# A change to a kernel

A Trainium2 kernel in Tile. Each change is traced through the code before it is run; then its result is given, and at the end why.

## The inputs

From the reference program:

~~~python
D_MODEL = 1024
BATCH = 1
SEQ = 512
DEPTH = 1
GRID_W = 64
CTX_LEN = 256
CONV_DIM = D_MODEL
CONV_WIDTH = 31
MLSTM_HEADS = 4
MLSTM_DIM = 2 * D_MODEL
MLSTM_HEAD_DIM = MLSTM_DIM // MLSTM_HEADS
QK_CONV_WIDTH = 5
CHUNK = 128
D_FF = 4 * D_MODEL
N_MOD = 6
EPS = 1e-6
M_INIT = -1e30
IN_SIZES = (CONV_DIM, CONV_DIM, MLSTM_DIM, MLSTM_DIM, MLSTM_DIM, MLSTM_DIM, 4 * MLSTM_HEADS, D_MODEL, D_MODEL)
IN_DIM = sum(IN_SIZES)
IN_SPLITS = tuple(sum(IN_SIZES[:i + 1]) for i in range(len(IN_SIZES) - 1))
kernel_name = 'hybrid_conformer_mlstm_prefix_dit'
_first_inputs = setup_inputs
_narrow_inputs = setup_inputs
~~~

The reference program's inputs, by name, type and shape:

~~~text
x: float32 [1, 512, 1024]
c: float32 [1, 1024]
ctx: float32 [1, 256, 1024]
c_ctx: float32 [1024]
w_mod: float32 [1, 1024, 6144]
b_mod: float32 [1, 6144]
norm1_g: float32 [1, 1024]
w_in: float32 [1, 1024, 12304]
mlstm_gate_b: float32 [1, 16]
qk_conv_w: float32 [1, 5, 4096]
conv_dw_w: float32 [1, 31, 1024]
conv_ln_g: float32 [1, 1024]
conv_ln_b: float32 [1, 1024]
w_conv_out: float32 [1, 1024, 1024]
mlstm_norm_g: float32 [1, 2048]
w_mlstm_out: float32 [1, 2048, 1024]
w_out: float32 [1, 1024, 1024]
norm2_g: float32 [1, 1024]
w_ff1: float32 [1, 1024, 4096]
w_ff2: float32 [1, 4096, 1024]
final_g: float32 [1024]
~~~

## The kernel

This version passes the check below. Parts that the changes do not touch are left out, as marked.

~~~python
from collections import deque
from contextlib import ExitStack
import concourse.bass as bass
from concourse import mybir
from concourse._compat import with_exitstack
from concourse.masks import make_identity
F32 = mybir.dt.float32
F32R = mybir.dt.float32r
AF = mybir.ActivationFunctionType
ALU = mybir.AluOpType
P = 128
D = 1024
KT = D // P
T = 512
C = 256
TOK = C + T
NT = T // P
H = 4
HD = 512
FF = 4096
NFF = FF // P
NS = 6
NX = 3
NE = 3
NWM = 4
LOWP = 800
EPS = 1e-6
NEG = -1e30
KS = HD ** -0.5
O_BM = 0
O_G1 = O_BM + 48
O_G2 = O_G1 + KT
O_LG = O_G2 + KT
O_LB = O_LG + KT
O_MG = O_LB + KT
O_GB = O_MG + 16
O_QK = O_GB + 1
O_DW = O_QK + 32 * 5
NCOL = O_DW + KT * 31
@with_exitstack
def block(ctx, tc, a, out):
    nc = tc.nc
    mm = nc.tensor.matmul
    cst = ctx.enter_context(tc.tile_pool(name="cst", bufs=1))
    wp = ctx.enter_context(tc.tile_pool(name="wp", bufs=4))
    hp = ctx.enter_context(tc.tile_pool(name="hp", bufs=8))
    dr = ctx.enter_context(tc.tile_pool(name="dr", bufs=1, space=bass.MemoryType.DRAM))
    col = cst.tile([P, NCOL], F32, name="col")
    ident = cst.tile([P, P], F32, name="ident")
    make_identity(nc, ident)
    ones = cst.tile([P, P], F32, name="ones")
    nc.gpsimd.memset(ones, 1.0)
    nhalf = cst.tile([P, 8], F32, name="nhalf")
    nc.gpsimd.memset(nhalf, -0.5)
    epsc = cst.tile([P, 1], F32, name="epsc")
    nc.gpsimd.memset(epsc, EPS)
    modc = cst.tile([P, 6, KT], F32, name="modc")
    affc = cst.tile([P, KT], F32, name="affc")
    zm = cst.tile([P, 8, 64], F32, name="zm")
    lns = [cst.tile([P, T], F32, name=f"lns{i}") for i in range(2)]
    def ccol(o, n=1):
        return col[:, o:o + n]
    def rstd_(dst, ms, n):
        nc.gpsimd.tensor_scalar(out=dst, in0=ms, scalar1=1.0, scalar2=EPS, op0=ALU.mult, op1=ALU.add)
        nc.gpsimd.tensor_tensor(out=dst, in0=dst, in1=nhalf[:, :n], op=ALU.pow)
    def rstd2(sq):
        nc.gpsimd.tensor_scalar(out=sq[:, 2:3], in0=sq[:, 0:1], scalar1=sq[:, 1:2], scalar2=EPS, op0=ALU.add, op1=ALU.add)
        nc.gpsimd.tensor_tensor(out=sq[:, 3:4], in0=sq[:, 2:3], in1=nhalf[:, :1], op=ALU.pow)
    def wraw(nm="wraw"):
        return wp.tile([P, D], F32, tag="wraw", name=nm, bufs=3)
    wlast = [None]
    mlast = [None]
    def wpiece(src, shape, scale=None, pin=lambda e, f: f()):
        k, n = shape
        raw = wraw()
        hi = wp.tile([P, D], F32R, tag="whi", name="whi")
        lo = wp.tile([P, D], F32R, tag="wlo", name="wlo")
        s = slice(0, k * n)
        nc.sync.dma_start(out=raw[:, s], in_=src)
        if scale is not None:
            nc.vector.tensor_tensor(out=raw, in0=raw, in1=scale, op=ALU.mult)
        pin("act", lambda: nc.scalar.copy(out=hi[:, s], in_=raw[:, s]))
        wlast[0] = pin("dve", lambda: nc.vector.tensor_tensor(out=lo[:, s], in0=raw[:, s], in1=hi[:, s].bitcast(F32),
                                                              op=ALU.subtract))
        return (hi[:, s].rearrange("p (k n) -> p k n", k=k), lo[:, s].rearrange("p (k n) -> p k n", k=k))
    def mm3(dst, l, r, start, stop):
        mm(dst, lhsT=l[0], rhs=r[0], start=start, stop=False)
        mm(dst, lhsT=l[0], rhs=r[1], start=False, stop=False)
        mlast[0] = mm(dst, lhsT=l[1], rhs=r[0], start=False, stop=stop)
    def split(hi, lo, src):
        nc.scalar.copy(out=hi, in_=src)
        return nc.vector.tensor_tensor(out=lo, in0=src, in1=hi.bitcast(F32), op=ALU.subtract)
    hT = [hp.tile([P, 2, TOK], F32R, tag="h", name=f"hT{k}") for k in range(KT)]
    def hsl(k, lo_, n):
        return hT[k][:, 0, lo_:lo_ + n], hT[k][:, 1, lo_:lo_ + n]
    def projT(dst, w, base, width):
        o = 0
        while o < width:
            n = min(512, width - o)
            for k in range(KT):
                mm3(dst[:, o:o + n], (w[0][:, k, :], w[1][:, k, :]), hsl(k, base + o, n), k == 0, k == KT - 1)
            o += n
    def projN(dsts, w, kp, base):
        for t, dst in enumerate(dsts):
            for kk in range(2):
                k = 2 * kp + kk
                mm3(dst, hsl(k, base + t * P, P), (w[0][:, kk, :], w[1][:, kk, :]), k == 0, k == KT - 1)
    cdr = dr.tile([KT, P, T], F32, name="cdr")
    hd = dr.tile([16, P, T], F32, name="hd")
    Hd = dr.tile([64, TOK], F32, name="Hd")
    sd = dr.tile([NS + NX + NE, P, T], F32, name="sd")
    queue = deque()
    def pump(n):
        while n > 0 and queue:
            queue.popleft()()
            n -= 1
    with ExitStack() as hs:
        hq2 = hs.enter_context(tc.tile_pool(name="hq2", bufs=2))
        hqa = hs.enter_context(tc.tile_pool(name="hqa", bufs=1))
        hq = hs.enter_context(tc.tile_pool(name="hq", bufs=1))
        p0s = ExitStack()
        p0 = p0s.enter_context(tc.tile_pool(name="p0", bufs=1))
        p0b = p0s.enter_context(tc.tile_pool(name="p0b", bufs=2))
        ps = ctx.enter_context(tc.tile_pool(name="ps", bufs=4, space=bass.MemoryType.PSUM))
        def bank(nm):
            return ps.tile([P, 512], F32, tag="b", name=nm, bufs=4)
        def bank_a(nm):
            return ps.tile([P, 512], F32, tag="a", name=nm, bufs=4)
        def crow(src, nm):
            r_ = p0.tile([P, D], F32, name=nm)
            nc.sync.dma_start(out=r_[0:1, :], in_=src)
            for n in range(2):
                nn = slice(n * 512, (n + 1) * 512)
                pc = bank("pcr")
                mm(pc, lhsT=ones[0:1, :], rhs=r_[0:1, nn], start=True, stop=True)
                slu = nc.scalar.activation(out=r_[:, nn], in_=pc, func=AF.Silu)
            return r_, slu
        pins = {}
        def pin(e, f):
            if e in pins:
                with tc.issue_after(pins[e].ins):
                    pins[e] = f()
            else:
                pins[e] = f()
            return pins[e]
        cL, pins["act"] = crow(a["c"][0:1, :], "cL")
        ssq = p0.tile([P, 6], F32, name="ssq")
        rs = p0.tile([P, 6], F32, name="rs")
        def xload(t):
            xt = p0.tile([P, D], F32, name=f"xt{t}")
            src = a["ctx"][t * P:(t + 1) * P, :] if t < 2 else a["x"][(t - 2) * P:(t - 1) * P, :]
            nc.sync.dma_start(out=xt, in_=src)
            return xt
        def xstat(t, xt, dve=False):
            junk = p0.tile([P, D], F32, tag=f"jnk{int(dve)}", name="junk")
            acc = ssq[:, t:t + 1]
            if dve:
                pin("dve", lambda: nc.vector.scalar_tensor_tensor(out=junk, in0=xt, scalar=1.0 / D, in1=xt, op0=ALU.mult,
                                                                  op1=ALU.mult, accum_out=acc))
            else:
                pin("act", lambda: nc.scalar.activation(out=junk, in_=xt, func=AF.Square, scale=1.0 / 32.0, accum_out=acc))
            rstd_(rs[:, t:t + 1], ssq[:, t:t + 1], 1)
        def xscale(t, xt, n):
            return nc.vector.tensor_scalar(out=xt[:, :n], in0=xt[:, :n], scalar1=rs[:, t:t + 1], scalar2=None,
                                           op0=ALU.mult)
        m1 = p0.tile([P, 2, KT, 2], F32, name="m1")
        def modload(j, parts=(1, 0)):
            r = {}
            for s in parts:
                raw = p0.tile([P, D], F32, tag="wm", name="wm", bufs=NWM)
                nc.sync.dma_start(out=raw, in_=a["wmt"][s, j])
                r[s] = raw
            return r
        def moddot1(j, c, cv, raw, s):
            return nc.vector.scalar_tensor_tensor(out=raw, in0=raw, scalar=1.0, in1=cv, op0=ALU.mult, op1=ALU.mult,
                                                  accum_out=m1[:, c, j, s:s + 1])
        def moddot(j, c, cv, raws=None):
            raws = raws or modload(j)
            for s in (1, 0):
                moddot1(j, c, cv, raws[s], s)
            modaff(j, c)
        def modaff(j, c):
            for s in (1, 0):
                nc.vector.tensor_scalar(out=m1[:, c, j, s:s + 1], in0=m1[:, c, j, s:s + 1],
                                        scalar1=ccol(O_BM + s * KT + j), scalar2=None, op0=ALU.add)
            return nc.vector.tensor_scalar(out=m1[:, c, j, 1:2], in0=m1[:, c, j, 1:2], scalar1=1.0,
                                           scalar2=ccol(O_G1 + j), op0=ALU.add, op1=ALU.mult)
        def hmake(j, c, pt, tl, o, p=lambda e, f: f()):
            n = len(tl) * P
            for i, xt in enumerate(tl):
                p("pe", lambda: nc.tensor.transpose(pt[:, i * P:(i + 1) * P], xt[:, j * P:(j + 1) * P], ident))
            hf = p0b.tile([P, T], F32, tag="hf", name="hf")
            hi, lo = hT[j][:, 0, o:o + n], hT[j][:, 1, o:o + n]
            p("act", lambda: nc.scalar.activation(out=hf[:, :n], in_=pt[:, :n], func=AF.Identity,
                                                  scale=m1[:, c, j, 1:2], bias=m1[:, c, j, 0:1]))
            p("act", lambda: nc.scalar.copy(out=hi, in_=hf[:, :n]))
            p("dve", lambda: nc.vector.tensor_tensor(out=lo, in0=hf[:, :n], in1=hi.bitcast(F32), op=ALU.subtract))
        xl = [xload(t + 2) for t in range(NT)]
        nc.sync.dma_start(out=col, in_=a["col"])
        raw0 = modload(0)
        for t in range(NT):
            xstat(t + 2, xl[t], t % 2 == 1)
        for t in range(NT - 1):
            pin("dve", lambda: xscale(t + 2, xl[t], 3 * P))
        pin("dve", lambda: moddot1(0, 0, cL, raw0[1], 1))
        pin("dve", lambda: xscale(NT + 1, xl[NT - 1], 3 * P))
        pin("dve", lambda: moddot1(0, 0, cL, raw0[0], 0))
        pin("dve", lambda: modaff(0, 0))
        sacc = [(bank_a if i < 4 else bank)("sacc") for i in range(NS)]
        off = lambda e, f: f()
        def products(j, w, rng):
            for i in rng:
                mm3(sacc[i], (w[0][:, i, :], w[1][:, i, :]), hsl(j, C, T), j == 0, j == KT - 1)
            pins["pe"] = mlast[0]
        def xrest(t):
            x_ = xl[t][:, 3 * P:]
            pin("act", lambda: nc.scalar.activation(out=x_, in_=x_, func=AF.Copy, scale=rs[:, t + 2:t + 3]))
        wn = wpiece(a["was"][0], (NS, P), pin=pin)
        hmake(0, 0, bank("pt"), xl, C, pin)
        for j in range(KT):
            w = wn
            if j < KT - 1:
                wn = wpiece(a["was"][j + 1], (NS, P), pin=off if j else pin)
                moddot(j + 1, 0, cL)
            if j == 0:
# ... lines 226 to 228 left out
            if j < KT - 1:
                hmake(j + 1, 0, bank("pt"), xl, C, (lambda e, f: pin(e, f) if e == "pe" else f()) if j else pin)
            if j == 0:
                xrest(2)
                xrest(3)
            products(j, w, range(NS // 2, NS))
        xc = [xload(t) for t in range(2)]
        for t in range(2):
            junk = p0.tile([P, D], F32, tag="jnk0", name="junk")
            nc.scalar.activation(out=junk, in_=xc[t], func=AF.Square, scale=1.0 / 32.0, accum_out=ssq[:, t:t + 1])
            rstd_(rs[:, t:t + 1], ssq[:, t:t + 1], 1)
            xscale(t, xc[t], D)
        cC, _ = crow(a["cc"][0:1, :], "cC")
        for i in range(NS):
            so = p0b.tile([P, T], F32, tag="hf", name="so")
            nc.scalar.activation(out=so, in_=sacc[i], func=AF.Sigmoid)
            nc.sync.dma_start(out=sd[i], in_=so)
        side = deque()
        def tick():
            if side:
                side.popleft()()
        def ctxpart(j):
            moddot(j, 1, cC)
            hmake(j, 1, bank("ptc"), xc, 0)
        for j in range(KT):
            side.append(lambda j=j: ctxpart(j))
        pools = {}
        def gates():
            with tc.tile_pool(name="p1", bufs=1) as p1:
                w = wpiece(a["wg"], (KT, P))
                Gc, Gl = bank_a("Gc"), bank_a("Gl")
                projT(Gc, w, 0, C)
                projT(Gl, w, C, T)
                msk = p1.tile([64, TOK], F32, name="msk")
                nc.sync.dma_start(out=msk, in_=a["msk"])
                one64 = p1.tile([64, TOK], F32, name="one64")
                nc.gpsimd.memset(one64, 1.0)
                Gs = p1.tile([P, TOK], F32, name="Gs")
                for r in range(4):
                    R = slice(32 * r, 32 * r + 32)
                    st = slice(None, None, -1) if r % 2 else slice(None)
                    gb = col[R, O_GB:O_GB + 1]
                    nc.scalar.activation(out=Gs[R, 0:C][:, st], in_=Gc[R, 0:C], func=AF.Identity, bias=gb)
                    nc.scalar.activation(out=Gs[R, C:TOK][:, st], in_=Gl[R, :], func=AF.Identity, bias=gb)
                zi = p1.tile([64, TOK], F32, name="zi")
                nc.scalar.copy(out=zi, in_=Gs[64:128, :])
                zf = Gs[0:64, :]
                L = p1.tile([64, TOK], F32, name="L")
                nc.vector.scalar_tensor_tensor(out=L, in0=zf, scalar=-1.0, in1=zf, op0=ALU.mult, op1=ALU.min)
                nc.scalar.activation(out=L, in_=L, func=AF.Exp)
                nc.scalar.activation(out=L, in_=L, func=AF.Ln, bias=ones[0:64, 0:1])
                nc.vector.scalar_tensor_tensor(out=L, in0=zf, scalar=0.0, in1=L, op0=ALU.min, op1=ALU.subtract)
                LM = p1.tile([64, TOK], F32, name="LM")
                nc.vector.tensor_tensor(out=LM, in0=L, in1=msk, op=ALU.mult)
                Fr = p1.tile([64, TOK], F32, name="Fr")
                Qp = p1.tile([64, TOK + 2], F32, name="Qp")
                Mx = p1.tile([64, TOK], F32, name="Mx")
                nc.gpsimd.memset(Qp, 0.0)
                nc.vector.tensor_tensor_scan(out=Mx, data0=L, data1=zi, initial=NEG, op0=ALU.add, op1=ALU.max)
                nc.vector.tensor_tensor_scan(out=Fr, data0=one64, data1=LM, initial=0.0, op0=ALU.mult, op1=ALU.add)
                nc.vector.tensor_tensor(out=LM, in0=L, in1=LM, op=ALU.subtract)
                nc.vector.tensor_tensor_scan(out=Qp[:, 1:TOK + 1][:, ::-1], data0=one64, data1=LM[:, ::-1],
                                             initial=0.0, op0=ALU.mult, op1=ALU.add)
                nc.vector.tensor_tensor(out=zi, in0=zi, in1=Fr, op=ALU.subtract)
                Hs = p1.tile([64, TOK], F32, name="Hs")
                Z = p1.tile([64, 2, T], F32, name="Z")
# ... lines 295 to 299 left out
                def finish():
                    pz = bank("pz")
                    for i in range(8):
                        nc.tensor.transpose(pz[:, i * 64:(i + 1) * 64], Z[:, i // 4, (i % 4) * P:(i % 4 + 1) * P],
                                            ident[0:64, 0:64])
                    nc.scalar.copy(out=zm.rearrange("p a b -> p (a b)"), in_=pz)
                return finish, p1
        def qk_tile(h, i, which, hi, lo):
            f = (16 if which == "k" else 0) + 4 * h + i
            w = wpiece(a["wqk"][f], (KT, P))
            raw = hq2.tile([P, 774], F32, tag="craw", name="craw")
            acc = hq2.tile([P, 770], F32, tag="cacc", name="cacc")
# ... lines 312 to 337 left out
        def glu_steps(j):
            up = hq2.tile([P, 8, 94], F32, tag="up", name="up")
            u = up[:, :, 15:79]
            def step(s):
                w = wpiece(a["wglu"][s, j], (KT, P))
                pg = bank("pg")
                projT(pg, w, C, T)
                pv = pg.rearrange("p (r c) -> p r c", r=8)
                if s:
                    nc.gpsimd.memset(up[:, :, 0:15], 0.0)
                    nc.gpsimd.memset(up[:, :, 79:94], 0.0)
                    nc.scalar.activation(out=u, in_=pv, func=AF.Sigmoid)
                else:
                    nc.vector.tensor_tensor(out=u, in0=pv, in1=u, op=ALU.mult)
                    conv31(j, up)
                tick()
            return [lambda: step(1), lambda: step(0)]
        def glu_tile(j):
            for st in glu_steps(j):
                st()
        def conv31(j, up):
            acc = hqa.tile([P, T], F32, tag="ca", name="ca", bufs=2)
            accv = acc.rearrange("p (r c) -> p r c", r=8)
            def tap(d):
                w_ = ccol(O_DW + 31 * j + d)
                if d == 0:
                    nc.scalar.activation(out=accv, in_=up[:, :, 0:64], func=AF.Copy, scale=w_)
                else:
                    nc.vector.scalar_tensor_tensor(out=accv, in0=up[:, :, d:d + 64], scalar=w_, in1=accv,
                                                   op0=ALU.mult, op1=ALU.add)
# ... lines 368 to 371 left out
        ln = {"m0": hqa.tile([P, T], F32, name="lnm0"), "s1": lns[0], "s2": lns[1]}
        def lnstat(j, acc, sq):
            if j == 0:
                pm0 = bank("pm0")
# ... lines 376 to 386 left out
        def lnfinish():
            mu, rv = ln["s1"], ln["s2"]
            p1_, p2_ = bank("ps1"), bank("ps2")
            mm(p1_, lhsT=ones, rhs=ln["s1"], start=True, stop=True)
            mm(p2_, lhsT=ones, rhs=ln["s2"], start=True, stop=True)
            nc.scalar.activation(out=mu, in_=p1_, func=AF.Copy, scale=1.0 / D)
            sq = hq2.tile([P, T], F32, tag="cacc", name="sq")
            nc.scalar.activation(out=sq, in_=mu, func=AF.Square)
            nc.vector.scalar_tensor_tensor(out=rv, in0=p2_, scalar=1.0 / D, in1=sq, op0=ALU.mult, op1=ALU.subtract)
            nc.vector.tensor_scalar(out=rv, in0=rv, scalar1=0.0, scalar2=None, op0=ALU.max)
            nc.scalar.activation(out=rv, in_=rv, func=AF.Sqrt, bias=epsc)
            nc.vector.reciprocal(out=rv, in_=rv)
        def ab_early(i):
            w = wpiece(a["wab"][i - NS], (KT, P))
            pg = bank("pab")
            projT(pg, w, C, T)
            so = hq2.tile([P, T], F32, tag="cacc", name="so")
            nc.scalar.activation(out=so, in_=pg, func=AF.Sigmoid)
            nc.sync.dma_start(out=sd[i], in_=so)
            tick()
        def k_proj(h):
            khi = pools["kv"].tile([P, 4, TOK], F32R, tag="kvh", name="khi")
            klo = pools["kv"].tile([P, 4, TOK], F32R, tag="kvl", name="klo")
            for i in range(4):
                qk_tile(h, i, "k", khi, klo)
            return khi, klo
        def q_proj(h):
            qhi = hq.tile([P, 4, T], F32R, tag="qh", name="qhi")
            qlo = hq.tile([P, 4, T], F32R, tag="ql", name="qlo")
            for i in range(4):
                qk_tile(h, i, "q", qhi, qlo)
            return qhi, qlo
        def p5_steps(h):
            sg = hq.tile([P, NT, HD], F32, tag="sg", name="sg")
            acc = []
            def step(kp):
                if kp == 0:
                    acc.extend(bank("p5") for _ in range(NT))
                projN(acc, wpiece(a["wp5"][h, kp], (2, HD)), kp, C)
                if kp == 3:
                    for t in range(NT):
                        nc.scalar.copy(out=sg[:, t, :], in_=acc[t])
            return sg, deque([lambda kp=kp: step(kp) for kp in range(4)])
        def attend(h, he, he2, khi, klo, qhi, qlo, more, mid):
            sg, p5 = p5_steps(h)
            def scores(t):
                sp = bank_a("spc"), bank_a("spl")
                tt = slice(t * P, (t + 1) * P)
                for x_, (o, n) in enumerate(((0, C), (C, T))):
                    for i in range(4):
                        mm3(sp[x_][:, :n], (qhi[:, i, tt], qlo[:, i, tt]),
                            (khi[:, i, o:o + n], klo[:, i, o:o + n]), i == 0, i == 3)
                return sp
# ... lines 440 to 443 left out
            for t in range(NT):
# ... lines 445 to 454 left out
                den = he2.tile([P, 4], F32, tag="den", name="den")
                E = []
                for d in range(2):
                    r = 32 * d + 4 * t + h
                    e = pools["E"].tile([P, TOK], F32, tag=f"E{d}", name=f"E{d}")
                    if d == 0:
                        nc.sync.dma_start(out=e[:, :dg + P], in_=Hd[r:r + 1, :dg + P].to_broadcast([P, dg + P]))
                    else:
                        nc.sync.dma_start(out=e[:, :C], in_=Hd[r:r + 1, T:TOK].to_broadcast([P, C]))
                        nc.sync.dma_start(out=e[:, dg:], in_=Hd[r:r + 1, t * P:T].to_broadcast([P, TOK - dg]))
                    sgn = 1 - 2 * d
                    nc.gpsimd.affine_select(out=e[:, dg:dg + P], in_=e[:, dg:dg + P], pattern=[[-sgn, P]],
                                            compare_op=ALU.is_ge, fill=NEG, base=0, channel_multiplier=sgn)
                    for o, n in ((0, dg + P),) if d == 0 else rng[1]:
                        nc.scalar.activation(out=e[:, o:o + n], in_=e[:, o:o + n], func=AF.Exp, bias=zm[:, t, r:r + 1])
                    for n_, (o, n) in enumerate(rng[d]):
                        nc.vector.scalar_tensor_tensor(out=e[:, o:o + n], in0=sp[n_][:, o - C * n_:o - C * n_ + n], scalar=KS,
                                                       in1=e[:, o:o + n], op0=ALU.mult, op1=ALU.mult,
                                                       accum_out=den[:, 2 * d + n_:2 * d + n_ + 1])
                    E.append(e)
                nc.vector.tensor_tensor(out=den[:, 0:3:2], in0=den[:, 0:3:2], in1=den[:, 1:4:2], op=ALU.add)
                dn = he2.tile([P, 2], F32, tag="dn", name="dn")
                nc.vector.scalar_tensor_tensor(out=dn, in0=den[:, 0:3:2], scalar=-1.0, in1=den[:, 0:3:2],
                                               op0=ALU.mult, op1=ALU.max)
                r = 4 * t + h
                nc.vector.tensor_tensor(out=dn, in0=dn, in1=zm[:, 4 + t, r:r + 33:32], op=ALU.max)
                nc.vector.reciprocal(out=dn, in_=dn)
                pm_ = he.tile([P, TOK], F32, tag="pm_", name="pm_")
                nc.vector.tensor_scalar(out=pm_[:, :dg + P], in0=E[0][:, :dg + P], scalar1=dn[:, 0:1],
                                        scalar2=None, op0=ALU.mult)
                for o, n in ((0, C), (dg, P)):
                    nc.vector.scalar_tensor_tensor(out=pm_[:, o:o + n], in0=E[1][:, o:o + n], scalar=dn[:, 1:2],
                                                   in1=pm_[:, o:o + n], op0=ALU.mult, op1=ALU.add)
                if t < NT - 1:
                    nc.vector.tensor_scalar(out=pm_[:, dg + P:], in0=E[1][:, dg + P:], scalar1=dn[:, 1:2],
                                            scalar2=None, op0=ALU.mult)
                if t < 2:
                    pth = he.tile([P, 6, P], F32R, tag=f"pth{t}", name="pth")
                    ptl = he.tile([P, 6, P], F32R, tag=f"ptl{t}", name="ptl")
                else:
                    if t == 2:
                        pth2 = hq.tile([P, 2, 6, P], F32R, tag="qh", name="pth2")
                        ptl2 = hq.tile([P, 2, 6, P], F32R, tag="ql", name="ptl2")
                    pth, ptl = pth2[:, t - 2], ptl2[:, t - 2]
                for hf in range(2):
                    tp = bank("tp")
                    for j in range(3):
                        jj = 3 * hf + j
                        nc.tensor.transpose(tp[:, j * P:(j + 1) * P], pm_[:, jj * P:(jj + 1) * P], ident)
                    js = slice(3 * hf, 3 * hf + 3)
                    split(pth[:, js, :], ptl[:, js, :], tp[:, :384].rearrange("p (j t) -> p j t", j=3))
                Ps.append((pth, ptl))
            pump(9)
            nc.scalar.activation(out=sg, in_=sg, func=AF.Sigmoid)
            vhi = pools["kv"].tile([P, 6, HD], F32R, tag="kvh", name="vhi")
            vlo = pools["kv"].tile([P, 6, HD], F32R, tag="kvl", name="vlo")
            pv = [(bank_a if j < 2 else bank)("pv") for j in range(6)]
            for kp in range(4):
                projN(pv, wpiece(a["wv"][h, kp], (2, HD)), kp, 0)
            for j in range(6):
                split(vhi[:, j, :], vlo[:, j, :], pv[j])
            def store(t, hm):
                st = he.tile([P, HD], F32, tag="st", name="st")
                nc.vector.transpose(out=st, in_=hm)
                for i in range(4):
                    nc.sync.dma_start(
                        out=hd[4 * h:4 * h + 4, :, t * P + 32 * i:t * P + 32 * i + 32].rearrange(
                            "k (b r) c -> r (k b) c", r=32),
                        in_=st[32 * i:32 * i + 32, :].rearrange("r (b c) -> r b c", c=32))
            for t in range(NT):
                po = bank("po")
                for j in range(6):
                    mm3(po, (Ps[t][0][:, j, :], Ps[t][1][:, j, :]), (vhi[:, j, :], vlo[:, j, :]), j == 0, j == 5)
                hm = he2.tile([P, HD], F32, tag="hm", name="hm")
                sq = he2.tile([P, 2], F32, tag="sq", name="sq")
                nc.scalar.activation(out=hm, in_=po, func=AF.Square, scale=HD ** -0.5, accum_out=sq[:, 0:1])
                rstd_(sq[:, 1:2], sq[:, 0:1], 1)
                nc.vector.scalar_tensor_tensor(out=hm, in0=po, scalar=sq[:, 1:2], in1=sg[:, t, :],
                                               op0=ALU.mult, op1=ALU.mult)
                store(t, hm)
                if mid and t == 1:
                    mid()
            pump(9)
        glu_tile(0)
        for i in range(NS, NS + NX):
            ab_early(i)
        qh = q_proj(0)
        while side:
            tick()
        p0s.close()
        pools["kv"] = hs.enter_context(tc.tile_pool(name="kvp", bufs=1))
        fin, _ = gates()
        kh = k_proj(0)
        fin()
        he = hs.enter_context(tc.tile_pool(name="he", bufs=1))
        he2 = hs.enter_context(tc.tile_pool(name="he2", bufs=2))
        pools["E"] = hs.enter_context(tc.tile_pool(name="heE", bufs=2))
        def lnend():
            pump(9)
            lnfinish()
        for h in range(H):
            if h:
                kh = k_proj(h)
                if h == H - 1:
                    glu_tile(7)
                qh = q_proj(h)
            if h < H - 1:
                attend(h, he, he2, *kh, *qh, lambda: glu_steps(2 * h + 1), None)
            else:
                attend(h, he, he2, *kh, *qh,
                              lambda: [lambda i=i: ab_early(i) for i in range(NS + NX, NS + NX + NE)], lnend)
            if h < H - 1:
                glu_tile(2 * h + 2)
    with ExitStack() as fs:
        ma = fs.enter_context(tc.tile_pool(name="ma", bufs=1))
        mp = fs.enter_context(tc.tile_pool(name="mp", bufs=16))
        m1p = fs.enter_context(tc.tile_pool(name="m1p", bufs=1))
        m2p = fs.enter_context(tc.tile_pool(name="m2p", bufs=3))
        m3p = fs.enter_context(tc.tile_pool(name="m3p", bufs=1))
        def big(shape, dt, nm):
            return ma.tile(shape, dt, tag="big", name=nm)
        def m4(shape, dt, nm):
            return mp.tile(shape, dt, tag="m", name=nm, bufs=8)
        def s2(nm, dt=F32):
            return mp.tile([P, T], dt, tag="s", name=nm, bufs=16)
        def h6(shape, dt, nm):
            return hp.tile(shape, dt, tag="h", name=nm)
        def t2(nm, n=T):
            return m2p.tile([P, n], F32, tag="t2", name=nm)
        cvb = big([P, KT, T], F32, "cv")
        cv = [cvb[:, j, :] for j in range(KT)]
        for j in range(KT):
            nc.sync.dma_start(out=cv[j], in_=cdr[j])
        cB = m3p.tile([P, D], F32, tag="r1", name="cB")
        nc.sync.dma_start(out=cB, in_=a["c"][0:1, :].to_broadcast([P, D]))
        nc.scalar.activation(out=cB, in_=cB, func=AF.Silu)
        mods = deque((ch, j) for ch in (2, 3, 4, 5) for j in range(KT))
        mraw = deque()
        def modfetch():
            if mods:
                ch, j = mods.popleft()
                raw = wp.tile([P, D], F32, tag="wm", name="wmt", bufs=2)
                nc.gpsimd.dma_start(out=raw, in_=a["wmt"][ch, j])
                mraw.append((ch, j, raw))
        def mod(after=None):
            if not mraw:
                return
            ch, j, raw = mraw.popleft()
            with tc.issue_after((after or wlast[0]).ins):
                nc.vector.scalar_tensor_tensor(out=raw, in0=raw, scalar=1.0, in1=cB, op0=ALU.mult, op1=ALU.mult,
                                               accum_out=modc[:, ch, j:j + 1])
            if j == KT - 1:
                nc.vector.tensor_tensor(out=modc[:, ch, :], in0=modc[:, ch, :], in1=ccol(O_BM + ch * KT, KT),
                                        op=ALU.add)
            modfetch()
        modfetch()
        modfetch()
        for j in range(KT):
            nc.vector.tensor_tensor(out=cv[j], in0=cv[j], in1=lns[0], op=ALU.subtract)
            nc.vector.tensor_tensor(out=cv[j], in0=cv[j], in1=lns[1], op=ALU.mult)
            lsilu = nc.scalar.activation(out=cv[j], in_=cv[j], func=AF.Silu, scale=ccol(O_LG + j), bias=ccol(O_LB + j))
        sig = [s2(f"sig{i}") for i in range(16)]
        for i in range(NS + NX + NE):
            nc.sync.dma_start(out=sig[i], in_=sd[i])
        def ab_tile(i):
            w = wpiece(a["wab"][i - NS], (KT, P))
            pg = bank("pab")
            projT(pg, w, C, T)
            with tc.issue_after(lsilu.ins):
                nc.scalar.activation(out=sig[i], in_=pg, func=AF.Sigmoid)
        for i in range(NS + NX + NE, 16):
            ab_tile(i)
            mod()
        act = []
        for j in range(KT):
            aj = m4([P, 2, T], F32R, "act")
            split(aj[:, 0, :], aj[:, 1, :], cv[j])
            act.append(aj)
        hm_ = []
        def hmload(k):
            if k == 0:
                hb = big([P, KT, 2, T], F32R, "hmT")
                hm_.extend(hb[:, i, :, :] for i in range(KT))
            if k >= KT:
                hm_.append(h6([P, 2, T], F32R, "hmT"))
            raw = t2("hraw")
            nc.sync.dma_start(out=raw, in_=hd[k])
            nc.scalar.activation(out=hm_[k][:, 0, :], in_=raw, func=AF.Copy, scale=ccol(O_MG + k))
            nc.vector.scalar_tensor_tensor(out=hm_[k][:, 1, :], in0=raw, scalar=ccol(O_MG + k),
                                           in1=hm_[k][:, 0, :].bitcast(F32), op0=ALU.mult, op1=ALU.subtract)
        for k in range(16):
            queue.append(lambda k=k: hmload(k))
        def row(src, r_, after=None):
            pr = bank("pr")
            with tc.issue_after((after or mlast[0]).ins):
                nc.tensor.transpose(pr[0:KT, 0:P], src, ident)
            t_ = t2("rowt", P)
            nc.scalar.copy(out=t_[0:KT, :], in_=pr[0:KT, 0:P])
            rd = dr.tile([KT, P], F32, name="rowd")
            nc.sync.dma_start(out=rd, in_=t_[0:KT, :])
            nc.sync.dma_start(out=r_, in_=rd.rearrange("j p -> (j p)")[None, :].to_broadcast([P, D]))
            return r_
        for j in range(KT):
# ... lines 658 to 662 left out
            pump(2)
            mod()
        ga1 = row(modc[:, 2, :], m1p.tile([P, D], F32, tag="r2", name="ga1"))
        yT = []
        ws = []
        for j in range(KT):
            pc = bank("pym")
            for s in range(2):
# ... lines 671 to 674 left out
                if s == 0:
                    mod()
            if j == KT - 1:
                ws = [wpiece(a["wo"][k], (1, D), ga1) for k in range(2)]
            y_ = sig[KT + j]
            nc.vector.tensor_tensor(out=y_, in0=pc, in1=y_, op=ALU.mult)
            nc.vector.tensor_tensor(out=y_, in0=y_, in1=sig[j], op=ALU.add)
            yt = m4([P, 2, T], F32R, "yT")
            split(yt[:, 0, :], yt[:, 1, :], y_)
            yT.append(yt)
            mod()
            if j == 6:
                nc.vector.tensor_scalar(out=affc, in0=modc[:, 4, :], scalar1=1.0, scalar2=None, op0=ALU.add)
                nc.vector.tensor_tensor(out=affc, in0=affc, in1=ccol(O_G2, KT), op=ALU.mult)
        x1 = []
        for t in range(NT):
            x_ = h6([P, D], F32, "x1")
            nc.sync.dma_start(out=x_, in_=a["x"][t * P:(t + 1) * P, :])
            x1.append(x_)
        aff2 = row(affc, h6([P, D], F32, "aff2"))
        sh2 = row(modc[:, 3, :], h6([P, D], F32, "sh2"))
        po = [(bank_a if i < 4 else bank)("pwo") for i in range(8)]
        NP1 = 5
        for k in range(KT):
            if k >= 2:
                ws.append(wpiece(a["wo"][k], (1, D), ga1))
            w = ws[k]
            if k < NP1:
                for t in range(NT):
                    tt = slice(t * P, (t + 1) * P)
                    for n in range(2):
                        nn = slice(n * 512, (n + 1) * 512)
                        mm3(po[2 * t + n], (yT[k][:, 0, tt], yT[k][:, 1, tt]), (w[0][:, 0, nn], w[1][:, 0, nn]),
                            k == 0, False)
        def w1first(i):
            raw = wraw()
            nc.sync.dma_start(out=raw, in_=a["w1"][i])
            hl = [[], []]
            for n in range(2):
                nn = slice(n * 512, (n + 1) * 512)
                hi, lo = s2("w1h", F32R), s2("w1l", F32R)
                split(hi, lo, raw[:, nn])
                for p_, x_ in ((0, hi), (1, lo)):
                    hl[p_] += [x_[:, k * P:(k + 1) * P] for k in range(4)]
            return hl
        w1 = [w1first(i) for i in range(4)]
        h2T = big([P, 2, KT, T], F32R, "h2T")
        sqs = [m2p.tile([P, 4], F32, name=f"ss{t}", bufs=1) for t in range(NT)]
        xhs = {}
        tlast = [None]
        def last_part(t):
            tt = slice(t * P, (t + 1) * P)
            for n in range(2):
                nn = slice(n * 512, (n + 1) * 512)
                for k in range(NP1, KT):
                    w = ws[k]
                    mm3(po[2 * t + n], (yT[k][:, 0, tt], yT[k][:, 1, tt]), (w[0][:, 0, nn], w[1][:, 0, nn]),
                        False, k == KT - 1)
                nc.vector.tensor_tensor(out=x1[t][:, nn], in0=po[2 * t + n], in1=x1[t][:, nn], op=ALU.add)
                nc.scalar.activation(out=po[2 * t + n], in_=x1[t][:, nn], func=AF.Square, scale=1.0 / 32.0,
                                     accum_out=sqs[t][:, n:n + 1])
            rstd2(sqs[t])
            return mlast[0]
        def scaled(t, hf):
            hh = slice(hf * 512, (hf + 1) * 512)
            xh = xhs[t, hf] = t2("xh")
            nc.vector.scalar_tensor_tensor(out=xh, in0=x1[t][:, hh], scalar=sqs[t][:, 3:4], in1=aff2[:, hh],
                                           op0=ALU.mult, op1=ALU.mult)
            nc.vector.tensor_tensor(out=xh, in0=xh, in1=sh2[:, hh], op=ALU.add)
        def turned(t, after):
            tt = slice(t * P, (t + 1) * P)
            for hf in range(2):
                pt = bank_a("pt2")
                with tc.issue_after(after.ins):
                    for k in range(4):
                        nc.tensor.transpose(pt[:, k * P:(k + 1) * P], xhs[t, hf][:, k * P:(k + 1) * P], ident)
                ptv = pt.rearrange("p (k t) -> p k t", k=4)
                kk = slice(4 * hf, 4 * hf + 4)
                tlast[0] = split(h2T[:, 0, kk, tt], h2T[:, 1, kk, tt], ptv)
        last_part(0)
        scaled(0, 0)
        scaled(0, 1)
        last_part(1)
        scaled(1, 0)
        turned(0, last_part(2))
        scaled(1, 1)
        l3 = last_part(3)
        scaled(2, 0)
        turned(1, l3)
        def rest(after):
            scaled(2, 1)
            scaled(3, 0)
            turned(2, after)
            scaled(3, 1)
            turned(3, after)
        NG = 8
        fg = m3p.tile([P, D], F32, tag="r1", name="fg")
        nc.sync.dma_start(out=fg, in_=a["fg"][0:1, :].to_broadcast([P, D]))
        def w1load(g):
            r = []
            for i in range(4):
                w = wpiece(a["w1"][4 * g + i], (KT, P))
                r.append([[w[p_][:, k, :] for k in range(KT)] for p_ in range(2)])
                mod(tlast[0])
            return r
        def ff1(g, ws):
            r = []
            pfs = []
            if g == 0:
                pfs = [bank("pf") for _ in range(4)]
            for o, n in ((0, 256), (256, 256)) if g == 0 else ():
                if o:
                    rest(mlast[0])
                for i in range(4):
                    for k in range(KT):
                        mm3(pfs[i][:, o:o + n], (ws[i][0][k], ws[i][1][k]),
                            (h2T[:, 0, k, o:o + n], h2T[:, 1, k, o:o + n]), k == 0, k == KT - 1)
            for i in range(4):
                w = ws[i]
                if g == 0:
                    pf = pfs[i]
                else:
                    pf = bank("pf")
                    for k in range(KT):
                        mm3(pf, (w[0][k], w[1][k]), (h2T[:, 0, k, :], h2T[:, 1, k, :]), k == 0, k == KT - 1)
                rl = t2("rl")
                nc.scalar.activation(out=rl, in_=pf, func=AF.Relu)
                nc.scalar.activation(out=rl, in_=rl, func=AF.Square)
                ft = h6([P, 2, T], F32R, "fT") if g % 2 == 0 else m4([P, 2, T], F32R, "fT")
                split(ft[:, 0, :], ft[:, 1, :], rl)
                r.append(ft)
            return r
        def w2load(g):
            r = []
            for i in range(4):
                raw = wraw("w2raw")
                nc.sync.dma_start(out=raw, in_=a["w2"][4 * g + i])
                nc.vector.tensor_tensor(out=raw, in0=raw, in1=ga2, op=ALU.mult)
                hi = m4([P, D], F32R, "w2h")
                nc.scalar.copy(out=hi, in_=raw)
                lo = []
                for n in range(2):
                    nn = slice(n * 512, (n + 1) * 512)
                    l_ = s2("w2l", F32R)
                    nc.vector.tensor_tensor(out=l_, in0=raw[:, nn], in1=hi[:, nn].bitcast(F32), op=ALU.subtract)
                    lo.append(l_)
                r.append((hi, lo))
            return r
        def ff2(g, ft, w2):
            for t in range(NT):
                tt = slice(t * P, (t + 1) * P)
                if g == NG - 1:
                    sq = m2p.tile([P, 4], F32, tag="ss", name="ss")
                for n in range(2):
                    nn = slice(n * 512, (n + 1) * 512)
                    pf = bank("pf2")
                    for i in range(4):
                        mm3(pf, (ft[i][:, 0, tt], ft[i][:, 1, tt]), (w2[i][0][:, nn], w2[i][1][n]), i == 0, i == 3)
                    nc.vector.tensor_tensor(out=x1[t][:, nn], in0=pf, in1=x1[t][:, nn], op=ALU.add)
                    if g == NG - 1:
                        xh = t2("xh")
                        nc.scalar.activation(out=xh, in_=x1[t][:, nn], func=AF.Square, scale=1.0 / 32.0,
                                             accum_out=sq[:, n:n + 1])
                        nc.vector.tensor_tensor(out=x1[t][:, nn], in0=x1[t][:, nn], in1=fg[:, nn], op=ALU.mult)
                if g == NG - 1:
                    rstd2(sq)
                    for n in range(2):
                        nn = slice(n * 512, (n + 1) * 512)
                        if n:
                            nc.vector.tensor_scalar(out=x1[t][:, nn], in0=x1[t][:, nn], scalar1=sq[:, 3:4],
                                                    scalar2=None, op0=ALU.mult)
                        else:
                            nc.scalar.activation(out=x1[t][:, nn], in_=x1[t][:, nn], func=AF.Copy, scale=sq[:, 3:4])
                        nc.sync.dma_start(out=out[t * P:(t + 1) * P, nn], in_=x1[t][:, nn])
        prev = None
        for g in range(NG):
            ft = ff1(g, w1)
            m_ = mlast[0]
            if g + 1 < NG:
                w1 = w1load(g + 1)
            if g == 0:
                ga2 = row(modc[:, 5, :], m1p.tile([P, D], F32, tag="r2", name="ga2"), m_)
            if prev is not None:
                ff2(*prev)
            w2 = w2load(g)
            prev = (g, ft, w2)
        ff2(*prev)
def _layout(np, i):
    x = np.ascontiguousarray
    f = {k: np.asarray(v) for k, v in i.items()}
    w_in = f["w_in"][0]
    d = {"x": x(f["x"][0]), "ctx": x(f["ctx"][0]), "c": x(f["c"]), "fg": x(f["final_g"][None, :])}
    def cols(v, n=P):
        return v.reshape(-1, n).T
    def tiles(w, n):
        k, m = w.shape
        return x(w.reshape(k // P, P, m // n, n).transpose(2, 1, 0, 3))
    gcol = np.zeros(P, np.int64)
    for r in range(P):
        kind = 1 if r < 64 else 0
        dirn = (r // 32) % 2
        gcol[r] = dirn * 8 + kind * 4 + r % 4
# ... lines 877 to 879 left out
    d["col"] = x(np.concatenate([
        cols(f["b_mod"][0]), cols(f["norm1_g"][0]), cols(f["norm2_g"][0]), cols(f["conv_ln_g"][0]),
        cols(f["conv_ln_b"][0]), cols(f["mlstm_norm_g"][0]), gb[gcol][:, None], qw, dw], axis=1))
    wm = f["w_mod"][0]
    d["wmt"] = x(wm.T.reshape(6, KT, P, D))
    d["cc"] = x(f["c_ctx"][None, :])
    d["wg"] = x(tiles(w_in[:, 10240:10256][:, gcol], P)[0].reshape(P, -1))
    d["wglu"] = tiles(w_in[:, 0:2048], P).reshape(2, KT, P, -1)
    d["wqk"] = tiles(w_in[:, 2048:6144], P).reshape(32, P, -1)
    def nat(w):
        return x(w.reshape(4, 2, P, H, HD).transpose(3, 0, 2, 1, 4).reshape(H, 4, P, -1))
    d["wv"] = nat(w_in[:, 6144:8192])
    d["wp5"] = nat(w_in[:, 8192:10240])
# ... lines 893 to 910 left out
def build(shapes):
    import concourse.bacc as bacc
    import concourse.tile as tile
    nc = bacc.Bacc("TRN2", target_bir_lowering=False, num_devices=1, dynamic_dma_scratch_size=4096)
    aps = {k: nc.dram_tensor(f"in_{k}", s, F32, kind="ExternalInput").ap() for k, s in shapes.items()}
    out = nc.dram_tensor("out_0_dram", (T, D), F32, kind="ExternalOutput").ap()
    with tile.TileContext(nc) as tc:
        block(tc, aps, out)
    return nc
def kernel(**inputs):
    import numpy as np
    from concourse.bass_utils import run_bass_kernel_spmd
    d = _layout(np, inputs)
    nc = build({k: v.shape for k, v in d.items()})
    r = run_bass_kernel_spmd(nc, [{f"in_{k}": v for k, v in d.items()}], core_ids=[0])
    return np.asarray(r.results[0]["out_0_dram"]).reshape(1, T, D)
~~~

## The check

Each version is built for the chip and then run in the instruction-level simulator with its race detector on. The run must end, and the outputs must be finite and agree with the reference within bounds. A version can fail by a data race, a semaphore race, a deadlock, NaN or inf, wrong values, a read of memory that it has not written, or a refusal by the build. The simulator fills memory that was never written with NaN and refuses most reads of bytes that still belong to an earlier tile. Tile gives a tile its slot at its first write; tiles of one tag take their slots in the order in which the code first writes them, while other ready work may be reordered; a deadlock over slots is found when the kernel is built.

## Change 1, to the kernel above

~~~diff
--- before.py
+++ after.py
@@ -20,8 +20,8 @@
 FF = 4096
 NFF = FF // P
 NS = 6
-NX = 3
-NE = 3
+NX = 5
+NE = 2
 NWM = 4
 LOWP = 800
 EPS = 1e-6
@@ -238,7 +238,9 @@
             nc.scalar.activation(out=junk, in_=xc[t], func=AF.Square, scale=1.0 / 32.0, accum_out=ssq[:, t:t + 1])
             rstd_(rs[:, t:t + 1], ssq[:, t:t + 1], 1)
             xscale(t, xc[t], D)
-        cC, _ = crow(a["cc"][0:1, :], "cC")
+        cC = p0.tile([P, D], F32, name="cC")
+        nc.sync.dma_start(out=cC, in_=a["cc"][0:1, :].to_broadcast([P, D]))
+        nc.scalar.activation(out=cC, in_=cC, func=AF.Silu)
         for i in range(NS):
             so = p0b.tile([P, T], F32, tag="hf", name="so")
             nc.scalar.activation(out=so, in_=sacc[i], func=AF.Sigmoid)
@@ -514,13 +516,22 @@
             for j in range(6):
                 split(vhi[:, j, :], vlo[:, j, :], pv[j])
             def store(t, hm):
-                st = he.tile([P, HD], F32, tag="st", name="st")
+                st = he2.tile([P, HD], F32, tag="st", name="st")
+                if h == H - 1:
+                    th = bank_a("th")
+                    for i in range(4):
+                        nc.tensor.transpose(th[:, i * P:(i + 1) * P], hm[:, i * P:(i + 1) * P], ident)
+                    nc.scalar.copy(out=st, in_=th)
+                    nc.sync.dma_start(out=hd[4 * h:4 * h + 4, :, t * P:(t + 1) * P].rearrange("i p t -> p i t"),
+                                      in_=st.rearrange("p (i t) -> p i t", i=4))
+                    return
                 nc.vector.transpose(out=st, in_=hm)
                 for i in range(4):
                     nc.sync.dma_start(
                         out=hd[4 * h:4 * h + 4, :, t * P + 32 * i:t * P + 32 * i + 32].rearrange(
                             "k (b r) c -> r (k b) c", r=32),
                         in_=st[32 * i:32 * i + 32, :].rearrange("r (b c) -> r b c", c=32))
+            pend = None
             for t in range(NT):
                 po = bank("po")
                 for j in range(6):
@@ -531,11 +542,16 @@
                 rstd_(sq[:, 1:2], sq[:, 0:1], 1)
                 nc.vector.scalar_tensor_tensor(out=hm, in0=po, scalar=sq[:, 1:2], in1=sg[:, t, :],
                                                op0=ALU.mult, op1=ALU.mult)
-                store(t, hm)
+                if h < H - 1:
+                    store(t, hm)
+                elif pend:
+                    store(*pend)
+                pend = (t, hm)
                 if mid and t == 1:
                     mid()
             pump(9)
-        glu_tile(0)
+            if h == H - 1:
+                store(*pend)
         for i in range(NS, NS + NX):
             ab_early(i)
         qh = q_proj(0)
@@ -552,19 +568,20 @@
         def lnend():
             pump(9)
             lnfinish()
+        glus = iter(range(KT))
         for h in range(H):
             if h:
                 kh = k_proj(h)
-                if h == H - 1:
-                    glu_tile(7)
+                if h == 1 or h == H - 1:
+                    glu_tile(next(glus))
                 qh = q_proj(h)
             if h < H - 1:
-                attend(h, he, he2, *kh, *qh, lambda: glu_steps(2 * h + 1), None)
+                attend(h, he, he2, *kh, *qh, lambda: glu_steps(next(glus)), None)
             else:
                 attend(h, he, he2, *kh, *qh,
                               lambda: [lambda i=i: ab_early(i) for i in range(NS + NX, NS + NX + NE)], lnend)
             if h < H - 1:
-                glu_tile(2 * h + 2)
+                glu_tile(next(glus))
     with ExitStack() as fs:
         ma = fs.enter_context(tc.tile_pool(name="ma", bufs=1))
         mp = fs.enter_context(tc.tile_pool(name="mp", bufs=16))
@@ -694,7 +711,7 @@
         aff2 = row(affc, h6([P, D], F32, "aff2"))
         sh2 = row(modc[:, 3, :], h6([P, D], F32, "sh2"))
         po = [(bank_a if i < 4 else bank)("pwo") for i in range(8)]
-        NP1 = 5
+        NP1 = 4
         for k in range(KT):
             if k >= 2:
                 ws.append(wpiece(a["wo"][k], (1, D), ga1))
@@ -722,7 +739,7 @@
         sqs = [m2p.tile([P, 4], F32, name=f"ss{t}", bufs=1) for t in range(NT)]
         xhs = {}
         tlast = [None]
-        def last_part(t):
+        def last_part(t, between=None):
             tt = slice(t * P, (t + 1) * P)
             for n in range(2):
                 nn = slice(n * 512, (n + 1) * 512)
@@ -733,6 +750,8 @@
                 nc.vector.tensor_tensor(out=x1[t][:, nn], in0=po[2 * t + n], in1=x1[t][:, nn], op=ALU.add)
                 nc.scalar.activation(out=po[2 * t + n], in_=x1[t][:, nn], func=AF.Square, scale=1.0 / 32.0,
                                      accum_out=sqs[t][:, n:n + 1])
+                if n == 0 and between:
+                    between()
             rstd2(sqs[t])
             return mlast[0]
         def scaled(t, hf):
@@ -758,15 +777,16 @@
         scaled(1, 0)
         turned(0, last_part(2))
         scaled(1, 1)
-        l3 = last_part(3)
+        last_part(3, lambda: turned(1, mlast[0]))
         scaled(2, 0)
-        turned(1, l3)
-        def rest(after):
-            scaled(2, 1)
-            scaled(3, 0)
-            turned(2, after)
-            scaled(3, 1)
-            turned(3, after)
+        scaled(2, 1)
+        def rest(i):
+            if i == 1:
+                scaled(3, 0)
+                turned(2, mlast[0])
+            elif i == 2:
+                scaled(3, 1)
+                turned(3, mlast[0])
         NG = 8
         fg = m3p.tile([P, D], F32, tag="r1", name="fg")
         nc.sync.dma_start(out=fg, in_=a["fg"][0:1, :].to_broadcast([P, D]))
@@ -783,12 +803,12 @@
             if g == 0:
                 pfs = [bank("pf") for _ in range(4)]
             for o, n in ((0, 256), (256, 256)) if g == 0 else ():
-                if o:
-                    rest(mlast[0])
                 for i in range(4):
                     for k in range(KT):
                         mm3(pfs[i][:, o:o + n], (ws[i][0][k], ws[i][1][k]),
                             (h2T[:, 0, k, o:o + n], h2T[:, 1, k, o:o + n]), k == 0, k == KT - 1)
+                    if not o:
+                        rest(i)
             for i in range(4):
                 w = ws[i]
                 if g == 0:
@@ -830,22 +850,26 @@
                     pf = bank("pf2")
                     for i in range(4):
                         mm3(pf, (ft[i][:, 0, tt], ft[i][:, 1, tt]), (w2[i][0][:, nn], w2[i][1][n]), i == 0, i == 3)
-                    nc.vector.tensor_tensor(out=x1[t][:, nn], in0=pf, in1=x1[t][:, nn], op=ALU.add)
+                    ad = nc.vector.tensor_tensor(out=x1[t][:, nn], in0=pf, in1=x1[t][:, nn], op=ALU.add)
                     if g == NG - 1:
-                        xh = t2("xh")
-                        nc.scalar.activation(out=xh, in_=x1[t][:, nn], func=AF.Square, scale=1.0 / 32.0,
+                        nc.scalar.activation(out=pf, in_=x1[t][:, nn], func=AF.Square, scale=1.0 / 32.0,
                                              accum_out=sq[:, n:n + 1])
-                        nc.vector.tensor_tensor(out=x1[t][:, nn], in0=x1[t][:, nn], in1=fg[:, nn], op=ALU.mult)
+                        if n == 0:
+                            nc.vector.tensor_scalar(out=sq[:, 2:3], in0=sq[:, 0:1], scalar1=EPS, scalar2=None,
+                                                    op0=ALU.add)
                 if g == NG - 1:
-                    rstd2(sq)
+                    with tc.issue_after(ad.ins):
+                        nc.vector.tensor_tensor(out=x1[t], in0=x1[t], in1=fg, op=ALU.mult)
+                    nc.scalar.activation(out=sq[:, 3:4], in_=sq[:, 1:2], func=AF.Sqrt, bias=sq[:, 2:3])
+                    nc.vector.reciprocal(out=sq[:, 3:4], in_=sq[:, 3:4])
                     for n in range(2):
                         nn = slice(n * 512, (n + 1) * 512)
                         if n:
+                            nc.scalar.activation(out=x1[t][:, nn], in_=x1[t][:, nn], func=AF.Copy, scale=sq[:, 3:4])
+                        else:
                             nc.vector.tensor_scalar(out=x1[t][:, nn], in0=x1[t][:, nn], scalar1=sq[:, 3:4],
                                                     scalar2=None, op0=ALU.mult)
-                        else:
-                            nc.scalar.activation(out=x1[t][:, nn], in_=x1[t][:, nn], func=AF.Copy, scale=sq[:, 3:4])
-                        nc.sync.dma_start(out=out[t * P:(t + 1) * P, nn], in_=x1[t][:, nn])
+                        (nc.scalar if n else nc.sync).dma_start(out=out[t * P:(t + 1) * P, nn], in_=x1[t][:, nn])
         prev = None
         for g in range(NG):
             ft = ff1(g, w1)
~~~

### Trace

1. Hunks in order.
 - `NX = 5`, `NE = 2`: sum NS+NX+NE goes 12 to 13; touches `sd`, both `ab_early` ranges, the `sig` loads and the `ab_tile` range.
 - `cC`: broadcast DMA plus in-place Silu instead of `crow`.
 - `store`: `st` moves to `he2` (2 slots); head 3 uses PE transposes into a tag "a" bank and one DMA to `hd`.
 - `pend`: head 3 stores one trip late.
 - `glu_tile(0)` removed; `glus` iterator hands out j.
 - `NP1 = 4`; `last_part` gains `between`; `rest(i)` is spread over the first half of `ff1(0)`.
 - `ff2` tail: Square into `pf`, Sqrt plus reciprocal, a whole-row `fg` multiply, second output DMA from the scalar queue.

2. `sd` and `sig`. `sd` has 13 rows. Rows 0-5 come from `sacc`, 6-10 from the first `ab_early` loop, 11-12 from head 3's `more()`. The load loop reads `sd[0..12]`, and `ab_tile` writes `sig[13..15]`. All 16 gates have one writer; `a["wab"]` indices run 0-9 as before. How `more()` enters the queue is in left-out lines of `attend`. The `ab_early` ticks may pop five `side` items, and `while side: tick()` drains any that are left before `p0s.close()`.

3. The shorter `ab_tile` loop also carries `mod()`. Does the number of `mod()` calls still suffice? `mods` holds 4 × 8 = 32 entries, in order ch 2, 3, 4, 5. Each `mod()` consumes one, and the bias add for a chunk happens only at its `j == KT - 1`.
 - Before: `range(12, 16)` gives 4; the following `for j in range(KT)` loop gives 8 (12); the `yT` loop gives 2 per trip, 16 (28); `w1load(1)` gives 4 (32). That is exactly 32 before `ga2 = row(modc[:, 5, :], ...)`.
 - After: `range(13, 16)` gives 3; then 11; then 27; then `w1load(1)` makes 31.

4. Consumers of each chunk with the new count. `ga1` reads ch 2 after 11 calls and needs 8: enough. `affc` at `j == 6` reads ch 4 after 11 + 14 = 25 calls and needs 24: enough by one. `sh2` reads ch 3 after 27 and needs 16: enough. `ga2` reads ch 5 after 31 and needs 32: short by one.

5. What is missing at `ga2`. Call 32 is (5, 7), whose `accum_out=modc[:, 5, 7:8]` is the first writer of that column. The bias add over `modc[:, 5, :]` sits in the same call. In program order `ga2` is built at g == 0, right after `w1load(1)`; call 32 comes in `w1load(2)` at g == 1. Tile orders a read after writes traced before it, so the later write cannot feed this read; it is made to come after it. `modc` lives in `cst` with bufs=1 and no memset, so column 47 of the tile holds never-written bytes. `nc.tensor.transpose(pr[0:KT, 0:P], src, ident)` reads all 8 columns. The other seven columns are written but lack `b_mod`.

6. Could left-out lines supply the extra call? Lines 658-662 and 671-674 stand inside the two loops counted. Unseen calls there would have made the earlier total exceed 32. The printed calls sum to exactly 32 in the passing version, so the printed lines support no slack. The diff adds no `mod()` anywhere.

7. `cC`. The DMA fills 128 partitions of `[P, D]` from the `[1, D]` input and Silu runs over the same bytes; `moddot(j, 1, cC)` reads them afterwards. Closed by `to_broadcast([P, D])`.

8. Head 3's `store`. `th[p, i*128+c] = hm[c, i*128+p]`, and the DMA puts it at `hd[12+i, p, t*128+c]`. The old block transpose puts feature 128k+32b+r at `hd[4h+k, 32b+r]`, the same place. `hm` has 2 slots: `hm` for t=2 reuses t=0's, whose reader `store(0)` is traced at t=1; t=3 reuses t=1's, read by `store(1)` at t=2. The final `store(*pend)` covers t=3. Tag "a" has four banks, and the four `pv` tiles there are freed by their `split` calls. The PSUM page of the Trainium skill allows ScalarE to read PSUM, which covers the copy to `st`.

9. Space at `attend`, bytes per partition: cst about 9448; wp 53248; hp 49152; hq2 18368; hqa 6144; hq 24576; a subtotal of 160936. Then kvp 24576, he 15360 (without `st`), he2 about 8384, heE 12288: about 221544. The p0 phase of the passing version is 160936 + 61632 = 222568, which fitted. The new figure is below it; unseen `attend` tiles would have to exceed about 1 KiB to change this.

10. `glus`. With one `more()` call per head: head 0 takes 0 and 1; head 1 takes 2, 3, 4; head 2 takes 5 and 6; head 3 takes 7. Eight values, no exhaustion.

11. `NP1 = 4`. `ws[4..7]` hold all four `whi`/`wlo` slots until `last_part(3)`. `w1first` uses only `wraw` and tag "s"; the next `wpiece` is in `w1load(1)`, after those reads. No cycle.

12. `rest(i)`. `turned(2)` and `turned(3)` are traced at i=1 and i=2, before the second half reads columns 256-511 of `h2T`. At most three `xh` tiles are live in `t2`'s 3 slots, and `pt2` uses tag "a", not the `pf` banks. `between` calls `turned(1, mlast[0])` after both `scaled(1, ...)`.

13. `ff2` tail. Square writes fp32 into `pf` after the DVE add read it. `sq[:, 2:3]` = sq0 + EPS, and Sqrt adds sq1: the same mean square plus EPS. The `fg` multiply over `x1[t]` follows both Squares by tracked dependence. Each of the two DMAs follows its own half's scaling.

14. Weighing. The riskiest new accesses in `store`, `rest` and `ff2` close. The call-count shortfall holds on every schedule: the `ga2` transpose reads `modc[:, 5, 7]` before anything has written it. Those bytes are NaN fill; the missing bias is secondary. The forecast is a failure first met as a read of never-written memory, with NaN as its visible form if the read itself is not named.

Verdict before the run: it reads memory that it has not written, or goes out of bounds (chance of passing: 4 in 100).

### Result

The version produced NaN or inf.

~~~text
NonfiniteError: pr_8458 has 128 nan elements, 12.5%
~~~

## Trying a fix

Steps 3 to 5 found this fault. The message's 128 nan elements, 12.5%, are one row of the 8 by 128 transpose output `pr` in `row`, matching the unwritten column 7 of chunk 5. One further `mod()` after the shortened `ab_tile` loop restores every later count.

~~~diff
--- before.py
+++ after.py
@@ -643,4 +643,5 @@
             ab_tile(i)
             mod()
+        mod()
         act = []
         for j in range(KT):
~~~

The loop gives 3 calls and the added line the fourth, so the totals return to 12, 28 and 32, and `ga2` is built after column 7 and the bias add. The two `wm` slots still rotate one fetch per call, so no space is added. The remaining risk is a second fault that the NaN hid, in the changed `ff2` tail, whose accesses step 13 found ordered. Chance of passing: 90 in 100.

The patched version passed the check.

The run confirms the cause: with one more `mod()` the NaN is gone and no second fault shows; the patched version was not run on a chip. The patch cures the fault, since entry (5, 7) and its bias add now precede `ga2`. It gives up no part of the change. By the code (not run), another call anywhere between `modfetch()` and `ga2` would do, for instance just before that `row` call. No hunk was tested alone, so none is proven by itself.

## Why change 1 failed

The rule comes from the code: each `mod()` call handles one of the 32 entries of `mods`, and only the last call for a chunk adds its bias, so the calls up to and including a chunk's last must be traced before that chunk's reader; for chunk 5, read by `ga2`, that is all 32. Before the change the four trips of the `ab_tile` loop protected `ga2`, with no call to spare.

A chip would be harmed too, by the code (not run): column 7 of chunk 5 would be whatever SBUF held, and the other seven would lack `b_mod`, so `ga2` scales `w2` wrongly.

The trace in hindsight. The trace's forecast was right in the cause: the run shows the fault as NaN in `pr`, the form that step 14 foresaw "if the read itself is not named". Steps 3 to 5 decided it, and their counts hold. Step 8 states a false number: it counts four `pv` tiles in tag "a", but `(bank_a if j < 2 else bank)("pv")` puts two there and four in tag "b"; its conclusion that `th` gets a bank does not depend on this.

Step 6 is weak: a total above 32 would be harmless, since `mod()` returns when `mraw` is empty, so it does not exclude calls in left-out lines. The single row of NaN and the one-call repair settle that. Steps 2, 9 and 10 rest partly on unseen lines of `attend`; the patched version passes with those hunks kept.

To carry over. When a change alters a loop bound, count again every side call that the loop body carries, here `mod()`, and compare the running total with what each consumer needs at the place where it reads.
